# A change to a kernel

A Trainium2 kernel in raw Bass. Each change is traced through the code before it is run; then its result is given, and at the end why.

## The inputs

From the reference program:

~~~python
D_MODEL = 1024
BATCH = 1
SEQ = 512
DEPTH = 1
CHUNK = 64
CONV_W = D_MODEL
CONV_A_K = 3
LRU_W = D_MODEL
LRU_HEADS = 8
LRU_BW = LRU_W // LRU_HEADS
CONV_B_K = 4
LRU_C = 8.0
D_FF = 4 * D_MODEL
N_MOD = 6
N_IN = 3 * CONV_W + 2 * LRU_W + 2 * D_MODEL
EPS = 1e-6
SPLITS = (CONV_W, 2 * CONV_W, 3 * CONV_W, 3 * CONV_W + LRU_W,
          3 * CONV_W + 2 * LRU_W, 3 * CONV_W + 2 * LRU_W + D_MODEL)
kernel_name = "hybrid_shortconv_rglru_sandwich_adaln"
_drawn_inputs = setup_inputs
def setup_inputs(seed: int = 0) -> dict:
    key = jax.random.key(seed)
    ks = jax.random.split(key, 24)
    L, D = DEPTH, D_MODEL
    f32 = jnp.float32
    def nrm(k, shape, scale):
        return jax.random.normal(k, shape, f32) * scale
    u = jax.random.uniform(ks[15], (L, LRU_W), f32, 0.9, 0.999)
    return {
        "x": nrm(ks[0], (BATCH, SEQ, D), 1.0),
        "c": nrm(ks[1], (BATCH, D), 1.0),
        "w_mod": nrm(ks[2], (L, D, N_MOD * D), 0.5 * D ** -0.5),
        "b_mod": nrm(ks[3], (L, N_MOD * D), 0.02),
        "g_pre_mix": 1.0 + nrm(ks[4], (L, D), 0.02),
        "g_post_mix": 1.0 + nrm(ks[5], (L, D), 0.02),
        "w_in": nrm(ks[6], (L, D, N_IN), D ** -0.5),
        "conv_a_w": nrm(ks[7], (L, CONV_A_K, CONV_W), CONV_A_K ** -0.5),
        "conv_a_b": nrm(ks[8], (L, CONV_W), 0.02),
        "w_a_out": nrm(ks[9], (L, CONV_W, D), CONV_W ** -0.5),
        "conv_b_w": nrm(ks[10], (L, CONV_B_K, LRU_W), CONV_B_K ** -0.5),
        "conv_b_b": nrm(ks[11], (L, LRU_W), 0.02),
        "w_gate_r": nrm(ks[12], (L, LRU_HEADS, LRU_BW, LRU_BW), LRU_BW ** -0.5),
        "b_gate_r": nrm(ks[13], (L, LRU_W), 0.02),
        "w_gate_i": nrm(ks[14], (L, LRU_HEADS, LRU_BW, LRU_BW), LRU_BW ** -0.5),
        "b_gate_i": nrm(ks[16], (L, LRU_W), 0.02),
        "lru_lambda": jnp.log(u) - jnp.log1p(-u),
        "w_b_out": nrm(ks[17], (L, LRU_W, D), LRU_W ** -0.5),
        "w_o": nrm(ks[18], (L, D, D), D ** -0.5),
        "g_pre_mlp": 1.0 + nrm(ks[19], (L, D), 0.02),
        "g_post_mlp": 1.0 + nrm(ks[20], (L, D), 0.02),
        "w_mlp_up": nrm(ks[21], (L, D, D_FF), D ** -0.5),
        "w_mlp_down": nrm(ks[22], (L, D_FF, D), D_FF ** -0.5),
    }
def setup_inputs(seed=0):
    import zlib
    import numpy as np
    out = dict(_drawn_inputs(seed))
    spreads = {}
    factors = {'g_pre_mix': 5.911,
     'g_post_mix': 8.0,
     'conv_a_b': 64.0,
     'conv_b_b': 64.0,
     'b_gate_r': 200.0,
     'b_gate_i': 200.0,
     'g_pre_mlp': 28.139,
     'g_post_mlp': 104.964}
    for name, (base, spread) in spreads.items():
        noise = np.random.default_rng([zlib.crc32(name.encode()), seed]).standard_normal(out[name].shape)
        drawn = base * np.exp(spread * noise) if base else spread * noise
        out[name] = __import__('jax').numpy.asarray(drawn.astype(out[name].dtype))
    for name, factor in factors.items():
        out[name] = (out[name] * factor).astype(out[name].dtype)
    return out
~~~

## The kernel

This version passes the check below. Parts that the changes do not touch are left out, as marked.

~~~python
import concourse.bass as bass
from concourse import mybir
from contextlib import ExitStack
def hybrid_layer_kernel(nc, x, c, w_mod, b_mod, g_pre_mix, g_post_mix, w_in, conv_a_w, conv_a_b,
                        w_a_out, conv_b_w, conv_b_b, w_gate_r, b_gate_r, w_gate_i, b_gate_i,
                        lru_lambda, w_b_out, w_o, g_pre_mlp, g_post_mlp, w_mlp_up, w_mlp_down, out):
    f32 = mybir.dt.float32
    f32r = mybir.dt.float32r
    ALU = mybir.AluOpType
    ACT = mybir.ActivationFunctionType
    AX = mybir.AxisListType
    ds = bass.ds
    P = 128
    SEQ, D = x.shape[1], x.shape[2]
    NB = D // P
    TB = SEQ // P
    FB = w_mlp_up.shape[2] // P
    HALF = D // 2
# ... lines 19 to 21 left out
    RING = 4
# ... lines 23 to 33 left out
    DGROUPS = KHALF // GROUP
    CHUNKS = 2 * DGROUPS
    w_in_v = w_in[0].rearrange("(k p) n -> p k n", p=P)
    w_a_v = w_a_out[0].rearrange("(k p) n -> p k n", p=P)
    w_b_v = w_b_out[0].rearrange("(k p) n -> p k n", p=P)
    w_o_v = w_o[0].rearrange("(k p) n -> p k n", p=P)
    w_up_v = w_mlp_up[0].rearrange("(k p) n -> p k n", p=P)
# ... lines 41 to 46 stand in the diff
    ctx = ExitStack()
    with ctx:
        def sem(name):
            return ctx.enter_context(nc.semaphore(name))
        def sb(name, shape, dt=f32):
            return ctx.enter_context(nc.sbuf_tensor(name, shape, dt))
        ident = sb("ident", [P, P])
        ones = sb("ones", [P, P])
# ... lines 55 to 57 left out
        mcol = sb("mcol", [P, 3 * NB])
# ... lines 59 to 67 left out
        ROW = SEQ * 4
# ... lines 69 to 73 left out
        O_XS, O_HT, O_YA, O_YB, O_RING, O_RAW, O_HM, O_MB, O_MR, O_GS = [
            base + KIB * k for k in (0, 16, 48, 80, 112, 144, 160, 176, 192, 200)]
        def at(name, shape, off, dt=f32):
            return nc.alloc_sbuf_tensor_at(name, shape, dt, offset=off)
        xs = at("xs", [P, TB, D], O_XS)
        sig_b = at("sig_b", [P, NB, SEQ], O_XS)
        ht_hi = at("ht_hi", [P, NB, SEQ], O_HT, f32r)
        ht_lo = at("ht_lo", [P, NB, SEQ], O_HT + 16 * KIB, f32r)
        wo2_hi = at("wo2_hi", [P, RING, D], O_HT, f32r)
        wo2_lo = at("wo2_lo", [P, RING, D], O_HT + 16 * KIB, f32r)
# ... lines 84 to 87 left out
        hid = at("hid", [P, FB, SEQ], O_HT)
        yb_hi = at("yb_hi", [P, NB, SEQ], O_YB, f32r)
        yb_lo = at("yb_lo", [P, NB, SEQ], O_YB + 16 * KIB, f32r)
        h2_hi = at("h2_hi", [P, 2, NB, TOK], O_YB, f32r)
        h2_lo = at("h2_lo", [P, 2, NB, TOK], O_YB + 16 * KIB, f32r)
        w_hi = at("w_hi", [P, RING, D], O_RING, f32r)
        w_lo = at("w_lo", [P, RING, D], O_RING + 16 * KIB, f32r)
        raw = at("raw", [P, RING, D], O_RAW)
# ... lines 96 to 104 stand in the diff
        sig_a = at("sig_a", [P, SEQ], O_GS + ROW)
        picked = at("picked", [P, HALF // P, P], O_GS)[:, :, :]
        M0_BUFS = 14
        mod0_raw = [at(f"mod0_raw{b}", [P, 2, 2 * P], off) for b, off in
                    enumerate([O_YB + 2 * KIB * b for b in range(12)] + [O_MR + 2 * KIB * b for b in range(2)])]
        mod0 = at("mod0", [P, 2, D], O_YB + 24 * KIB)
        vrows = at("vrows", [P, P], O_MB + 12 * KIB)
        erows = at("erows", [3 * NB, P], O_MB + 12 * KIB + 512)
        crows = at("crows", [NB, P], O_MB + 13 * KIB)
        raw0 = at("raw0", [P, NB, N_FIRST * P], O_YA)
        raw0b = at("raw0b", [P, NB, 2 * P], O_YA + 24 * KIB)
        w0_hi = at("w0_hi", [P, W0_RING, N_FIRST * P], O_XS, f32r)
        w0_lo = at("w0_lo", [P, W0_RING, N_FIRST * P], O_MB, f32r)
        xc, xc_hi, xc_lo, c_sb, ca, r_t, i_t, t_t, a_t, q_t = [
            at(nm, [P, SEQ], O_YB + ROW * k, f32r if nm in ("xc_hi", "xc_lo") else f32)
# ... lines 120 to 125 left out
        y1 = at("y1", [P, D], O_HM)
        xn2 = at("xn2", [P, D], O_HM + 4 * KIB)
        junk = at("junk", [P, D], O_HM + 12 * KIB)
        junk0 = at("junk0", [P, D], O_GS)
        relu_t = at("relu_t", [P, 2, SEQ], O_GS)
        h2f = [at("h2f0", [P, NB, TOK], O_MB + 4 * KIB), at("h2f1", [P, NB, TOK], O_MR)]
        tx = at("tx", [P, 4, NB // 2 * TOK], O_HT + 16 * KIB)
        tx_hi = [at(f"tx_hi{i}", [P, NB // 2, TOK], off, f32r)
                 for i, off in enumerate((O_HM, O_HM + 4 * KIB, O_MB, O_MB + 8 * KIB))]
        tx_lo = [at(f"tx_lo{i}", [P, NB // 2, TOK], off, f32r)
                 for i, off in enumerate((O_HM + 8 * KIB, O_HM + 12 * KIB, O_MB + 4 * KIB, O_MR))]
# ... lines 137 to 160 left out
        ps = ctx.enter_context(nc.psum_tensor("ps", [P, 8, HALF], f32))
        B_R, B_I, B_T0, B_T1 = 4, 5, 6, 7
# ... lines 163 to 210 left out
        pool_in0 = sem("pool_in0")
# ... lines 212 to 242 left out
        unit_done = sem("unit_done")
        kblock_done = sem("kblock_done")
        xb_copied = sem("xb_copied")
        xc_tap = sem("xc_tap")
# ... lines 247 to 262 left out
        c_copied = sem("c_copied")
        cv_ready = sem("cv_ready")
        ca_tap = sem("ca_tap")
        ca_conv = sem("ca_conv")
        ya_f32 = sem("ya_f32")
        ya_hi_ready = sem("ya_hi_ready")
        ya_lo_ready = sem("ya_lo_ready")
        gelu_ready = sem("gelu_ready")
        yb_f32 = sem("yb_f32")
        yb_hi_ready = sem("yb_hi_ready")
        yb_lo_ready = sem("yb_lo_ready")
        siga_ready = sem("siga_ready")
# ... lines 275 to 284 stand in the diff
        bout_scaled = sem("bout_scaled")
        m_f32 = sem("m_f32")
        m_hi_ready = sem("m_hi_ready")
        m_lo_ready = sem("m_lo_ready")
        y_done = sem("y_done")
# ... lines 290 to 351 left out
        def done(n, j):
# ... lines 353 to 359 left out
        def wait(eng, semaphore, count):
            if not isinstance(count, int) or count > 0:
                eng.wait_ge(semaphore, count)
        def mm3(dst, l_hi, l_lo, r_hi, r_lo, first, last, chained=False):
            nc.tensor.matmul(dst, l_hi, r_hi, start=first, stop=False, skip_group_check=chained)
# ... lines 365 to 378 left out
        RAW_SLOTS = RING + CHUNKS
        RAW_Y = (2, 6, 0, 4, 1, 5, 3, 7)
        down_raw = [raw[:, j, :] for j in range(RING)] + [raw_y[:, j, :] for j in RAW_Y]
        down_raw_in = raw_in + rows_in[0:CHUNKS]
# ... lines 383 to 386 left out
            return 16 * turn + (raw_count(U_DOWN) if slot < RING else rows_before(slot - RING) + 16)
        def w_dn_part(upper, right, c):
            k = KHALF * upper + 2 * c
            return w_dn_v[:, k:k + 2, right * HALF:(right + 1) * HALF]
        DOWN_PART = {D_A11: (0, 0), D_A12: (1, 0), D_A22: (1, 1)}
# ... lines 392 to 397 stand in the diff
            first = {D_S1: (0, 1), D_S3: (0, 0)}
            added = {D_S1: (1, 1), D_S2: (0, 0), D_S4: (1, 0), D_S3: (0, 1)}
            before = {D_S2: D_S1, D_S4: D_S2}
            for p in SUMS:
                for c in range(CHUNKS):
                    start = w_dn_part(*first[p], c) if p in first else w_sums[SUMS.index(before[p]), c]
# ... lines 404 to 409 left out
        def wait_down(eng, p, tb):
            if tb == 0:
                eng.wait_ge(prod_done, PRODUCTS * NPAIR + p + 1)
            else:
                eng.wait_ge(unit_done, U_DOWN + CHUNKS * (p + 1))
# ... lines 415 to 434 left out
        def _(sp_eng):
            def load_unit(u, slot, src):
                wait(sp_eng, w_lo_ready, split_count(u - RING))
# ... lines 438 to 442 left out
            def load_gates(n):
                wait(sp_eng, g_lo_ready, n)
                sp_eng.dma_start(graw[:, 0, :], w_gate_r[0, ds(n, 1)].rearrange("a p j -> p (a j)")).then_inc(graw_in, 16)
                sp_eng.dma_start(graw[:, 1, :], w_gate_i[0, ds(n, 1)].rearrange("a p j -> p (a j)")).then_inc(graw_in, 16)
# ... lines 447 to 505 left out
            sp_eng.wait_ge(mod_acc, 8 * NB)
            sp_eng.dma_start(g_bc[:, 0, :], g_post_mix[0:1, :].to_broadcast([P, D])).then_inc(gbc_in, 16)
            sp_eng.dma_start(g_bc[:, 1, :], g_post_mlp[0:1, :].to_broadcast([P, D])).then_inc(gbc_in, 16)
# ... lines 509 to 517 left out
            def load_pair(n, b):
# ... lines 519 to 525 left out
                for i, (ks, col) in enumerate(((lower, f2), (upper, f2), (lower, f1), (upper, f1))):
                    sp_eng.dma_start(up_raw[:, b, i, :].rearrange("p (k n) -> p k n", k=NB // 2),
                                     w_up_v[:, ks, ds(col, P)]).then_inc(up_raw_in[b], 16)
# ... lines 529 to 548 left out
            for i in range(RAW_SLOTS, CHUNKS * PRODUCTS):
                p, c = divmod(i, CHUNKS)
                if p in SUMS and c == 0:
                    sp_eng.wait_ge(sums_in, sums_count(CHUNKS * (SUMS.index(p) + 1)))
                load_chunk(i)
            for i, t in enumerate(Z_ORDER):
                for h in range(2):
                    sp_eng.wait_ge(z_out, 2 * i + h + 1)
                    sp_eng.dma_start(out_v[:, t, h * HALF:(h + 1) * HALF],
                                     xs[:, t, h * HALF:(h + 1) * HALF]).then_inc(out_done, 16)
            sp_eng.wait_ge(out_done, 16 * 2 * TB)
        @block.gpsimd
        def _(pool):
# ... lines 562 to 565 left out
            nc.gpsimd.memset(ones[:, :], 1.0).then_inc(const_ready, 1)
            nc.gpsimd.memset(eps_t[:, :], EPS).then_inc(const_ready, 1)
            def first_units_lo(k):
                pool.wait_ge(w0_hi_ready, k + 1)
                nc.gpsimd.tensor_tensor(w0_lo[:, k % W0_RING, :], raw0[:, k, :],
                                        w0_hi[:, k % W0_RING, :].bitcast(f32), ALU.subtract).then_inc(w0_lo_ready, 1)
            def input_lo(k):
                pool.wait_ge(h_hi, k + 1)
                nc.gpsimd.tensor_tensor(ht_lo[:, k, :], xnt[:, k, :], ht_hi[:, k, :].bitcast(f32), ALU.subtract).then_inc(h_lo, 1)
# ... lines 575 to 586 left out
            nc.gpsimd.memset(cvp[:, 0:KA - 1], 0.0).then_inc(const_ready, 1)
            pieces = list(sum_pieces())
            def sum_piece(n):
                dst, start, more = pieces[n]
                wait(pool, sums_in, sums_count(n))
# ... lines 592 to 603 stand in the diff
            A = nc.scalar.activation
            def split_hi(u, slot, u_free=None):
                if u_free is None:
                    u_free = 0 if isinstance(u, int) and u < N_FIRST + RING else u - RING + 1
                wait(act, unit_done, u_free)
                act.wait_ge(raw_in[slot], raw_count(u))
                A(w_hi[:, slot, :], raw[:, slot, :], ACT.Copy).then_inc(w_hi_ready, 1)
# ... lines 611 to 615 left out
            A(c_act[:, :], ps[:, B_T0, 0:NB], ACT.Sigmoid).then_inc(sig_c, 1)
            A(ysum[:, 3 * TB - 2:3 * TB - 1], eps_t[:, 0:1], ACT.Sqrt)
            for t in range(TB):
                act.wait_ge(xr_in[t], 16)
                wait(act, x_sq, t)
                A(junk0[:, :], xs[:, t, :], ACT.Square, accum_out=stat[:, t:t + 1]).then_inc(x_sq, 1)
                act.wait_ge(x_sq, t + 1)
                A(stat[:, 4 + t:5 + t], stat[:, t:t + 1], ACT.Sqrt, scale=1.0 / D, bias=eps_t[:, 0:1]).then_inc(x_sqrt, 1)
            def first_units_hi(k):
# ... lines 625 to 627 left out
                A(w0_hi[:, k % W0_RING, :], raw0[:, k, :], ACT.Copy).then_inc(w0_hi_ready, 1)
            def modulate(k, g):
                act.wait_ge(col0_ready, col0_count(g))
                A(xnt[:, k, :], ps[:, k, :] if g == 0 else xnt[:, k, :], ACT.Identity, scale=s_mix[:, k:k + 1],
                  bias=mcol[:, k:k + 1]).then_inc(h_f32, 1)
                act.wait_ge(h_f32, k + 1)
                A(ht_hi[:, k, :], xnt[:, k, :], ACT.Copy).then_inc(h_hi, 1)
            act.wait_ge(x_tr, X_BANKS)
            for k in (4, 5, 2):
                A(xnt[:, k, :], ps[:, k, :], ACT.Copy).then_inc(xnt_ready, 1)
# ... lines 638 to 641 left out
            for k, late in X_LATE.items():
                A(xnt[:, k, :], ps[:, late, :], ACT.Copy).then_inc(xnt_ready, 1)
# ... lines 644 to 655 left out
            for i in range(2):
                A(w_hi[:, 2 + i, :].rearrange("p (k n) -> p k n", k=NB), raw0b[:, :, i * P:(i + 1) * P],
                  ACT.Copy).then_inc(w_hi_ready, 1)
            def split_gates(n):
                wait(act, gates_done, n)
                act.wait_ge(graw_in, 32 * (n + 1))
                A(g_hi[:, :, :], graw[:, :, :], ACT.Copy).then_inc(g_hi_ready, 1)
            def recurrence(n):
                act.wait_ge(gates_done, n + 1)
                bank_r, bank_i = gate_banks(n)
                A(r_t[:, :], ps[:, bank_r, :], ACT.Sigmoid, bias=cols[:, ds(C_BR + n, 1)]).then_inc(r_ready, 1)
                A(i_t[:, :], ps[:, bank_i, :], ACT.Sigmoid, bias=cols[:, ds(C_BI + n, 1)]).then_inc(i_ready, 1)
                act.wait_ge(r_ready, n + 1)
                A(t_t[:, :], r_t[:, :], ACT.Tanh, scale=k_pos[:, ds(n, 1)]).then_inc(t_ready, 1)
                A(a_t[:, :], r_t[:, :], ACT.Exp, scale=k_neg[:, ds(n, 1)]).then_inc(a_ready, 1)
# ... lines 671 to 675 left out
            def mix(n, after_xb, splits, ahead_of_ya=lambda: None):
                xb_bank = bank(n, 0)
                act.wait_ge(unit_done, done(n, 0))
                wait(act, xc_conv, 3 * n)
                A(xbp[:, KB - 1:], ps[:, xb_bank, :], ACT.Copy).then_inc(xb_copied, 1)
                wait(act, ix_ready, n)
                A(xc[:, :], ps[:, xb_bank, :], ACT.Identity, scale=cols[:, ds(C_BW + (KB - 1) * NB + n, 1)],
                  bias=cols[:, ds(C_BB + n, 1)]).then_inc(xc_tap, 1)
                first = isinstance(n, int)
                if first:
                    act.wait_ge(unit_done, done(n, 1))
                    wait(act, cv_ready, n)
                    A(c_sb[:, :], ps[:, bank(n, 1), :], ACT.Copy).then_inc(c_copied, 1)
# ... lines 689 to 691 left out
                wait(act, gates_done, n)
                act.wait_ge(xc_conv, 3 * (n + 1))
                A(xc_hi[:, :], xc[:, :], ACT.Copy).then_inc(xc_hi_ready, 1)
                split_gates(n)
                if not first:
                    act.wait_ge(unit_done, 4 * n + 2)
                    wait(act, cv_ready, n)
                    A(c_sb[:, :], ps[:, 1, :], ACT.Copy).then_inc(c_copied, 1)
                if splits[1] is not None:
                    split_hi(splits[1], splits[1] % RING if isinstance(n, int) else 1)
                act.wait_ge(cv_ready, n + 1)
                wait(act, ya_lo_ready, n)
                A(ca[:, :], cvp[:, KA - 1:], ACT.Identity, scale=cols[:, ds(C_AW + (KA - 1) * NB + n, 1)],
                  bias=cols[:, ds(C_AB + n, 1)]).then_inc(ca_tap, 1)
                if splits[2] is not None:
                    split_hi(splits[2], splits[2] % RING if isinstance(n, int) else 2)
                ahead_of_ya()
                act.wait_ge(ya_f32, n + 1)
                A(ya_hi[:, ds(n, 1), :], ca[:, None, :], ACT.Copy).then_inc(ya_hi_ready, 1)
                if splits[3] is not None:
                    split_hi(splits[3], splits[3] % RING if isinstance(n, int) else 3)
            act.wait_ge(const_ready, 6)
            act.wait_ge(sp_step, SP_STEPS + 1)
            mix(0, lambda: None, (8, None, 9, 10), lambda: recurrence(0))
            mix(1, lambda: recurrence_root(0), (None, 11, None, None))
            with act.Fori(2, NB) as n:
                split_hi(4 * n + RING, 0)
# ... lines 719 to 738 stand in the diff
                split_hi(U_GATE + 4 * n + 5, 1)
                act.wait_ge(yb_f32, n + 1)
                A(yb_hi[:, ds(n, 1), :], gel[:, None, :], ACT.Copy).then_inc(yb_hi_ready, 1)
# ... lines 742 to 761 stand in the diff
                    act.wait_ge(unit_done, U_BOUT + k + 1)
                act.wait_ge(raw_in[j], raw_count(U_WO + k))
                A((wo2_hi if k < RING else w_hi)[:, j, :], raw[:, j, :], ACT.Copy).then_inc(w_hi_ready, 1)
            for n in range(NB):
                if n in WO_FRONT:
                    w_o_hi(WO_FRONT[n])
                act.wait_ge(m_f32, n + 1)
                A(m_hi[:, n, :], hm[:, n, :], ACT.Copy).then_inc(m_hi_ready, 1)
# ... lines 770 to 774 left out
            def y_squares(t):
                if t < TB - 1:
                    act.wait_ge(y_done, t + 1)
                else:
                    act.wait_ge(unit_done, U_UP)
                for h in range(2):
                    A(junk[:, h * HALF:(h + 1) * HALF], ps[:, 2 * (t % 2) + h, :], ACT.Square,
                      accum_out=ysum[:, 2 * t + h:2 * t + h + 1]).then_inc(y_sq, 1)
                    if h == 0:
                        act.wait_ge(y_sq, 3 * t + 1)
                        A(ysum[:, 2 * TB + t:2 * TB + t + 1], ysum[:, 2 * t:2 * t + 1], ACT.Identity, scale=1.0 / D,
                          bias=eps_t[:, 0:1]).then_inc(y_sq, 1)
                act.wait_ge(y_sq, 3 * t + 3)
                A(stat[:, 12:13], ysum[:, 2 * t + 1:2 * t + 2], ACT.Sqrt, scale=1.0 / D,
# ... lines 789 to 791 left out
            for t in range(TB):
# ... lines 793 to 800 left out
                A(stat[:, 13:14], stat[:, t:t + 1], ACT.Sqrt, scale=1.0 / D, bias=eps_t[:, 0:1]).then_inc(x1_sqrt, 1)
# ... lines 802 to 806 left out
                if t == 2:
                    act.wait_ge(gm_ready, 2)
                act.wait_ge(xn2_tr, t + 1)
                for k in range(NB // 2):
                    A(h2f[t // 2][:, k, t % 2 * P:(t % 2 + 1) * P], ps[:, B_R + 2 * (t % 2), k * P:(k + 1) * P], ACT.Identity,
                      scale=s_mlp[:, k:k + 1], bias=mcol[:, NB + k:NB + k + 1]).then_inc(h2_f32, 1)
                for part, semaphore in enumerate((h2_f32, h2_f32_dve)):
                    act.wait_ge(semaphore, NB // 2 * (t + 1))
                    ks = slice(part * NB // 2, (part + 1) * NB // 2)
                    cs = slice(t % 2 * P, (t % 2 + 1) * P)
                    A(h2_hi[:, t // 2, ks, cs], h2f[t // 2][:, ks, cs], ACT.Copy).then_inc(h2_hi_ready, 1)
            def conv_hidden(j):
                act.wait_ge(unit_done, U_UP + j + 1)
                wait(act, hid_ready, j - 1)
# ... lines 821 to 823 left out
            def tx_split_hi(i, count):
                act.wait_ge(tx_f32, count)
                A(tx_hi[i][:, :, :].rearrange("p k n -> p (k n)"), tx[:, i, :], ACT.Copy).then_inc(tx_hi_ready, 1)
            def op_hi_a1(n, b):
                act.wait_ge(up_raw_in[b], 64 * (n // 2 + 1) if isinstance(n, int) else 32 * (n - b + 2))
                A(wop_hi[:, OP_A11:OP_A12 + 1, :], up_raw[:, b, 2:4, :], ACT.Copy).then_inc(wop_hi_ready, 1)
            def op_hi_s21(n):
                act.wait_ge(sums_ready, 3 * n + 2)
                A(wop_hi[:, OP_S2:OP_S1 + 1, :], sums21(n), ACT.Copy).then_inc(wop_hi_ready, 1)
            def op_hi_s34(n):
                act.wait_ge(sums_ready, 3 * n + 3)
                A(wop_hi[:, OP_S3:OP_S4 + 1, :], sums34(n), ACT.Copy).then_inc(wop_hi_ready, 1)
            def op_hi_a22(n, b):
                A(wop_hi[:, OP_A22, :], up_raw[:, b, 1, :], ACT.Copy).then_inc(wop_hi_ready, 1)
            def hidden_f1(n):
# ... lines 839 to 841 left out
                A(hid[:, ds(NCONV + 2 * n, 1), :], cf[:, 0:1, :], ACT.Square).then_inc(hid_ready, 1)
# ... lines 843 to 875 left out
            def pair(n, b, more):
                first = isinstance(n, int) and n == 0
# ... lines 878 to 974 left out
        def _(dve):
            V = nc.vector
            def f(t):
                return t.bitcast(f32)
# ... lines 979 to 1009 left out
            def accumulate(g, blocks):
                ks = GROUPS[g]
                cs = slice(ks[0] * P, (ks[-1] + 1) * P)
# ... lines 1013 to 1046 left out
            V.tensor_tensor(ht_lo[:, 0, :], xnt[:, 0, :], f(ht_hi[:, 0, :]), ALU.subtract).then_inc(h_lo, 1)
# ... lines 1048 to 1059 left out
            for i in range(2):
                dve.wait_ge(w_hi_ready, split_count(N_FIRST + i))
                V.tensor_tensor(w_lo[:, 2 + i, :].rearrange("p (k n) -> p k n", k=NB), raw0b[:, :, i * P:(i + 1) * P],
                                f(w_hi[:, 2 + i, :]).rearrange("p (k n) -> p k n", k=NB), ALU.subtract).then_inc(w_lo_ready, 1)
            def diagonal_product(src, count):
                wait(dve, diag_step, 2 * count)
                V.tensor_tensor(picked, src.rearrange("p (b j) -> p b j", j=P),
                                ident[:, None, :].to_broadcast([P, HALF // P, P]), ALU.mult).then_inc(diag_step, 1)
            def diagonal_sum(dst, count):
                dve.wait_ge(diag_step, 2 * count + 1)
                V.tensor_reduce(dst, picked, AX.X, ALU.add).then_inc(diag_step, 1)
            def recurrence_gates(n):
# ... lines 1072 to 1074 left out
                V.scalar_tensor_tensor(q_t[:, :], q_t[:, :], 1.0, t_t[:, :], ALU.add, ALU.mult).then_inc(q2_ready, 1)
            def recurrence_scan(n):
# ... lines 1077 to 1080 left out
                V.tensor_tensor_scan(hm[:, ds(n, 1), :].rearrange("p a n -> p (a n)"), a_t[:, :], i_t[:, :], 0.0, ALU.mult, ALU.add).then_inc(scan_ready, 1)
            def mix(n, after_conv, splits, ahead_of_ya=lambda: None):
                first = isinstance(n, int)
                if first:
                    dve.wait_ge(unit_done, done(n, 2))
                    dve.wait_ge(c_copied, n + 1)
                    wait(dve, ca_conv, 2 * n)
                    V.tensor_tensor(cvp[:, KA - 1:], c_sb[:, :], ps[:, bank(n, 2), :], ALU.mult).then_inc(cv_ready, 1)
                dve.wait_ge(xc_tap, n + 1)
                for k in range(KB - 1):
                    wait(dve, xc_conv, 3 * n + k)
                    V.scalar_tensor_tensor(xc[:, :], xbp[:, k:k + SEQ], cols[:, ds(C_BW + k * NB + n, 1)], xc[:, :],
                                           ALU.mult, ALU.add).then_inc(xc_conv, 1)
                after_conv()
                dve.wait_ge(xc_hi_ready, n + 1)
                wait(dve, gates_done, n)
                V.tensor_tensor(xc_lo[:, :], xc[:, :], f(xc_hi[:, :]), ALU.subtract).then_inc(xc_lo_ready, 1)
                dve.wait_ge(g_hi_ready, n + 1)
                V.tensor_tensor(g_lo[:, :, :], graw[:, :, :], f(g_hi[:, :, :]), ALU.subtract).then_inc(g_lo_ready, 1)
                if not first:
                    dve.wait_ge(unit_done, 4 * n + 3)
                    dve.wait_ge(c_copied, n + 1)
                    wait(dve, ca_tap, n)
                    V.tensor_tensor(cvp[:, KA - 1:], c_sb[:, :], ps[:, 2, :], ALU.mult).then_inc(cv_ready, 1)
                if splits[0] is not None:
                    split_lo(splits[0], splits[0] % RING)
                if splits[1] is not None:
                    split_lo(splits[1], splits[1] % RING if isinstance(n, int) else 1)
                dve.wait_ge(ca_tap, n + 1)
                for k in range(KA - 1):
                    wait(dve, ca_conv, 2 * n + k)
                    V.scalar_tensor_tensor(ca[:, :], cvp[:, k:k + SEQ], cols[:, ds(C_AW + k * NB + n, 1)], ca[:, :],
                                           ALU.mult, ALU.add).then_inc(ca_conv, 1)
                if splits[2] is not None:
                    split_lo(splits[2], splits[2] % RING if isinstance(n, int) else 2)
                dve.wait_ge(unit_done, done(n, 3))
                dve.wait_ge(ca_conv, 2 * (n + 1))
                V.tensor_tensor(ca[:, :], ca[:, :], ps[:, bank(n, 3), :], ALU.mult).then_inc(ya_f32, 1)
                ahead_of_ya()
                dve.wait_ge(ya_hi_ready, n + 1)
                V.tensor_tensor(ya_lo[:, ds(n, 1), :], ca[:, None, :], f(ya_hi[:, ds(n, 1), :]), ALU.subtract).then_inc(ya_lo_ready, 1)
                if splits[3] is not None:
                    split_lo(splits[3], splits[3] % RING if isinstance(n, int) else 3)
            mix(0, lambda: None, (8, None, 9, 10), lambda: recurrence_gates(0))
            mix(1, lambda: recurrence_scan(0), (None, 11, None, None))
            with dve.Fori(2, NB) as n:
                split_lo(4 * n + RING, 0)
                recurrence_gates(n - 1)
                mix(n, lambda: recurrence_scan(n - 1), (None,) + tuple(4 * n + RING + j for j in range(1, RING)))
# ... lines 1130 to 1140 stand in the diff
                        wait(dve, mod_acc, 8 * n + 2 * j + a)
                        V.scalar_tensor_tensor(modb[:, ds(n * HALF, HALF)], modraw[:, j % 2, a, :],
                                               c_act[:, 2 * j + a:2 * j + a + 1], modb[:, ds(n * HALF, HALF)],
                                               ALU.mult, ALU.add).then_inc(mod_acc, 1)
                mod_chunk(0)
                dve.wait_ge(gelu_ready, n + 1)
# ... lines 1147 to 1153 stand in the diff
                V.tensor_tensor(yb_lo[:, ds(n, 1), :], gel[:, None, :], f(yb_hi[:, ds(n, 1), :]), ALU.subtract).then_inc(yb_lo_ready, 1)
                mod_chunk(2)
                dve.wait_ge(unit_done, U_GATE + 4 * n + 3)
                dve.wait_ge(siga_ready, n + 1)
                V.tensor_tensor(hm[:, ds(n, 1), :], sig_a[:, None, :], ps[:, 2:3, :], ALU.mult).then_inc(m_part, 1)
# ... lines 1159 to 1189 stand in the diff
                                           ALU.add, ALU.mult).then_inc(colf_ready, 1)
                dve.wait_ge(m_hi_ready, n + 1)
                V.tensor_tensor(m_lo[:, n, :], hm[:, n, :], f(m_hi[:, n, :]), ALU.subtract).then_inc(m_lo_ready, 1)
                if n < RING:
                    split_lo(U_BOUT + n + RING, n)
                if n in WO_BACK:
                    w_o_lo(WO_BACK[n])
            def sum_13(n, b):
                dve.wait_ge(up_raw_in[b], 64 * (n // 2 + 1) if isinstance(n, int) else 32 * (n - b + 2))
                V.tensor_tensor(sums13(n), up_raw[:, b, 1:3, :],
                                up_raw[:, b, 0:1, :].to_broadcast([P, 2, QUAD]), ALU.add).then_inc(sums_ready, 1)
            def sum_2(n, b):
                dve.wait_ge(sums_ready, 3 * n + 1)
                V.tensor_tensor(sums21(n)[:, 0, :], sums21(n)[:, 1, :], up_raw[:, b, 2, :], ALU.add).then_inc(sums_ready, 1)
            def sum_4(n, b):
                dve.wait_ge(sums_ready, 3 * n + 2)
# ... lines 1206 to 1214 stand in the diff
                                    modb[:, h * HALF:(h + 1) * HALF], ALU.mult).then_inc(y_gained, 1)
                dve.wait_ge(y_sqrt, t + 1)
                V.reciprocal(stat[:, 14:15], stat[:, 12:13]).then_inc(y_rstd, 1)
                dve.wait_ge(y_rstd, t + 1)
                dve.wait_ge(y_gained, 2 * t + 2)
                dve.wait_ge(xr_in[t], 32)
                V.scalar_tensor_tensor(xs[:, t, :], y1[:, :], stat[:, 14:15], xs[:, t, :], ALU.mult, ALU.add).then_inc(x1_ready, 1)
# ... lines 1222 to 1228 left out
                wait(dve, xn2_tr, t)
# ... lines 1230 to 1237 left out
                cs = slice(t % 2 * P, (t % 2 + 1) * P)
                for k in range(NB // 2, NB):
                    V.tensor_scalar(h2f[t // 2][:, k, cs], ps[:, B_I + 2 * (t % 2), (k - NB // 2) * P:(k - NB // 2 + 1) * P],
                                    s_mlp[:, k:k + 1], mcol[:, NB + k:NB + k + 1], ALU.mult, ALU.add).then_inc(h2_f32_dve, 1)
                if t == TB - 1:
                    sum_4(0, 0)
                for part in range(2):
                    dve.wait_ge(h2_hi_ready, 2 * t + part + 1)
                    ks = slice(part * NB // 2, (part + 1) * NB // 2)
                    V.tensor_tensor(h2_lo[:, t // 2, ks, cs], h2f[t // 2][:, ks, cs], f(h2_hi[:, t // 2, ks, cs]),
                                    ALU.subtract).then_inc(h2_lo_ready, 1)
            b11, b21, b12, b22 = [h2f[half][:, part * NB // 2:(part + 1) * NB // 2, :].rearrange("p k n -> p (k n)")
                                  for half in range(2) for part in range(2)]
            def tx_split_lo(i, count):
                dve.wait_ge(tx_hi_ready, count)
                V.tensor_tensor(tx_lo[i][:, :, :].rearrange("p k n -> p (k n)"), tx[:, i, :],
                                f(tx_hi[i][:, :, :]).rearrange("p k n -> p (k n)"), ALU.subtract).then_inc(tx_lo_ready, 1)
            def op_lo_a1(n, b):
                dve.wait_ge(wop_hi_ready, SPLITS * n + 1)
                V.tensor_tensor(wop_lo[:, OP_A11:OP_A12 + 1, :], up_raw[:, b, 2:4, :], f(wop_hi[:, OP_A11:OP_A12 + 1, :]),
                                ALU.subtract).then_inc(wop_lo_ready, 1)
            def op_lo_s21(n):
                dve.wait_ge(wop_hi_ready, SPLITS * n + 2)
                V.tensor_tensor(wop_lo[:, OP_S2:OP_S1 + 1, :], sums21(n), f(wop_hi[:, OP_S2:OP_S1 + 1, :]),
                                ALU.subtract).then_inc(wop_lo_ready, 1)
            def op_lo_s34(n):
                dve.wait_ge(wop_hi_ready, SPLITS * n + 3)
                V.tensor_tensor(wop_lo[:, OP_S3:OP_S4 + 1, :], sums34(n), f(wop_hi[:, OP_S3:OP_S4 + 1, :]),
                                ALU.subtract).then_inc(wop_lo_ready, 1)
            def op_lo_a22(n, b):
                dve.wait_ge(wop_hi_ready, SPLITS * n + 4)
                V.tensor_tensor(wop_lo[:, OP_A22, :], up_raw[:, b, 1, :], f(wop_hi[:, OP_A22, :]),
                                ALU.subtract).then_inc(wop_lo_ready, 1)
            def pair(n, b, more):
# ... lines 1272 to 1281 left out
                wait(dve, cf1_relu, n)
                wait(dve, hid_ready, NCONV + 2 * n - 1)
                V.tensor_tensor(cf[:, 0, 0:TOK], p1_sb[:, :], ps[:, R3[b], 0:TOK], ALU.add).then_inc(c11_ready, 1)
# ... lines 1285 to 1289 left out
                wait(dve, cf2_relu, 2 * n)
                V.tensor_tensor(c22_sb[:, :], p5_sb[:, :], ps[:, R1[b], 0:TOK], ALU.add).then_inc(c22_ready, 1)
# ... lines 1292 to 1298 left out
                V.tensor_tensor(cf[:, 0, TOK:SEQ], u2_sb[:, :], ps[:, R2[b], 0:TOK], ALU.add).then_inc(c12_ready, 1)
            def split_lo_down(i):
                dve.wait_ge(w_hi_ready, split_count(U_DOWN + i))
                V.tensor_tensor(w_lo[:, i % RING, :], down_raw[i % RAW_SLOTS], f(w_hi[:, i % RING, :]), ALU.subtract).then_inc(w_lo_ready, 1)
# ... lines 1303 to 1344 left out
            def z_gain(t, h, src):
                cs = slice(h * HALF, (h + 1) * HALF)
                V.tensor_tensor(y2[:, t % 2, cs], src, modb[:, 3 * D + h * HALF:3 * D + (h + 1) * HALF],
                                ALU.mult).then_inc(y_gained, 1)
            def z_rows(t, gained):
# ... lines 1350 to 1353 left out
                for h in range(2):
                    cs = slice(h * HALF, (h + 1) * HALF)
# ... lines 1356 to 1389 left out
        def _(pe):
# ... lines 1391 to 1426 left out
            nc.tensor.transpose(ps[:, B_T0, P:P + NEARLY], erows[:, :], ident[0:NEARLY, 0:NEARLY]).then_inc(cols_sum, 1)
# ... lines 1428 to 1450 left out
            for k in range(NB):
                pe.wait_ge(w0_lo_ready, k + 1)
                pe.wait_ge(h_lo, k + 1)
                for i, (j, col, n) in enumerate(FIRST_UNITS):
# ... lines 1455 to 1462 left out
                    cs = slice(col * P, (col + 1) * P)
                    last = mm3(ps[:, bank(n, j), :], w0_hi[:, k % W0_RING, cs], w0_lo[:, k % W0_RING, cs],
                               ht_hi[:, k, :], ht_lo[:, k, :], k == 0, k == NB - 1)
                    if k == NB - 1:
                        last.then_inc(unit_done, 1)
# ... lines 1468 to 1471 left out
            def gates(n):
                pe.wait_ge(xc_lo_ready, n + 1)
                pe.wait_ge(g_lo_ready, n + 1)
                bank_r, bank_i = gate_banks(n)
                if isinstance(n, int) and n < 2:
                    pe.wait_ge(c_copied, n + 1)
                    pe.wait_ge(cv_ready, n + 1)
                else:
                    pe.wait_ge(r_ready, n)
                mm3(ps[:, bank_r, :], g_hi[:, 0, :], g_lo[:, 0, :], xc_hi[:, :], xc_lo[:, :], True, True)
                if not isinstance(n, int) or n >= 2:
                    pe.wait_ge(i_ready, n)
                mm3(ps[:, bank_i, :], g_hi[:, 1, :], g_lo[:, 1, :], xc_hi[:, :], xc_lo[:, :], True, True).then_inc(gates_done, 1)
            def mix(n):
                pe.wait_ge(xc_tap, n)
                column_unit(4 * n, 0, ht_hi, ht_lo, 0)
                gates(n - 1)
                pe.wait_ge(c_copied, n)
                column_unit(4 * n + 1, 1, ht_hi, ht_lo, 1)
                pe.wait_ge(cv_ready, n)
                column_unit(4 * n + 2, 2, ht_hi, ht_lo, 2)
                pe.wait_ge(ya_f32, n)
                column_unit(4 * n + 3, 3, ht_hi, ht_lo, 3)
            gates(0)
            column_unit(N_FIRST + 1, 3, ht_hi, ht_lo, bank(1, 3))
            pe.wait_ge(xc_tap, 1)
            column_unit(8, 0, ht_hi, ht_lo, 0)
            pe.wait_ge(r_ready, 1)
            column_unit(9, 1, ht_hi, ht_lo, 1)
            gates(1)
            pe.wait_ge(i_ready, 1)
            column_unit(10, 2, ht_hi, ht_lo, 2)
            pe.wait_ge(xc_tap, 2)
# ... lines 1505 to 1511 stand in the diff
                after_g()
                pe.wait_ge(bank_sems[1], n + before)
                column_unit(u + 1, 1, ht_hi, ht_lo, 1)
# ... lines 1515 to 1537 stand in the diff
                    column_unit(U_BOUT + RING * q + j, j, yb_hi, yb_lo, j)
            TR_AFTER = 5
            def transposes(t):
                pe.wait_ge(xn2_ready, t + 1)
                if t >= 2:
# ... lines 1543 to 1548 left out
            for t in range(TB):
# ... lines 1550 to 1554 left out
                for k in order:
# ... lines 1556 to 1559 left out
                    for h in range(2):
                        cs = slice(h * HALF, (h + 1) * HALF)
                        last = mm3(ps[:, 2 * (t % 2) + h, :], m_hi[:, k, t * P:(t + 1) * P], m_lo[:, k, t * P:(t + 1) * P],
                                   wh[:, k % RING, cs], wl[:, k % RING, cs], k == order[0], k == order[-1])
                    if t == TB - 1:
                        last.then_inc(unit_done, 1)
# ... lines 1566 to 1569 left out
            def up_first(j, half, halfway=lambda: None):
                pe.wait_ge(w_lo_ready, split_count(U_UP + j))
                for k in range(NB):
                    if k % (NB // 2) == 0:
                        pe.wait_ge(h2_lo_ready, 4 * half + 3 + k // (NB // 2))
# ... lines 1575 to 1581 left out
                if half == 1:
                    last.then_inc(unit_done, 1)
# ... lines 1584 to 1590 left out
            def product(op, x_hi, x_lo, bank, opens, closes):
                for k in range(NB // 2):
                    cs = slice(k * P, (k + 1) * P)
# ... lines 1594 to 1599 left out
            def pair(n, b, more):
                first = isinstance(n, int) and n == 0
                pe.wait_ge(wop_lo_ready, SPLITS * n + 1)
                wait(pe, cf2_relu, 2 * n - 3)
# ... lines 1604 to 1606 left out
                wait(pe, c11_ready, n - 1)
# ... lines 1608 to 1613 left out
                wait(pe, c12_ready, n - 1)
# ... lines 1615 to 1628 left out
            def down(a, tb, ks):
                p, g = divmod(a, DGROUPS)
                for k in ks:
# ... lines 1632 to 1634 left out
                    cs = slice(k % 2 * HALF, (k % 2 + 1) * HALF)
# ... lines 1636 to 1683 left out
~~~

## The check

Each version is built for the chip and then run in the instruction-level simulator with its race detector on. The run must end, and the outputs must be finite and agree with the reference within bounds. A version can fail by a data race, a semaphore race, a deadlock, NaN or inf, wrong values, a read of memory that it has not written, or a refusal by the build. The simulator fills memory that was never written with NaN and refuses most reads of bytes that still belong to an earlier tile.

## Change 1, to the kernel above

~~~diff
--- before.py
+++ after.py
@@ -41,6 +41,7 @@
     w_dn_v = w_mlp_down[0].rearrange("(k p) n -> p k n", p=P)
     w_mod_v = w_mod[0].rearrange("(k p) n -> p k n", p=P)
     w_sums = nc.dram_tensor("w_dn_sums", (4, CHUNKS, P, 2, HALF), f32, kind="Internal").ap()
+    mod_row = nc.dram_tensor("mod_row", (1, 4 * D), f32, kind="Internal").ap()
     x_v = x[0].rearrange("(t p) d -> p t d", p=P)
     out_v = out[0].rearrange("(t p) d -> p t d", p=P)
     COL_B, COL_C, COL_V, COL_XB, COL_G, COL_UA, COL_UB = [j * D for j in range(7)]
@@ -96,9 +97,6 @@
         xnt = at("xnt", [P, NB, SEQ], O_HM)
         hm = at("hm", [P, NB, SEQ], O_HM)
         modb = at("modb", [P, 4 * D], O_MB)
-        modb_lo = at("modb_lo", [P, 4 * D], O_MB, f32r)
-        modb_hi = at("modb_hi", [P, HALF], O_XS + (NB - 1) * ROW, f32r)
-        modb_hi_last = at("modb_hi_last", [P, HALF], O_HT, f32r)
         modraw = at("modraw", [P, 2, 2, HALF], O_MR)
         g_bc = at("g_bc", [P, 2, D], O_MR)
         gel = at("gel", [P, SEQ], O_GS)
@@ -275,10 +273,6 @@
         m_part = sem("m_part")
         sigb_ready = sem("sigb_ready")
         mod_acc = sem("mod_acc")
-        mod_hi_ready = sem("mod_hi_ready")
-        mod_lo_ready = sem("mod_lo_ready")
-        mod_sum = sem("mod_sum")
-        mod_copied = sem("mod_copied")
         diag_step = sem("diag_step")
         colf_ready = sem("colf_ready")
         gm_ready = sem("gm_ready")
@@ -392,6 +386,10 @@
         def chunk_rows(i):
             p, c = divmod(i, CHUNKS)
             return w_sums[SUMS.index(p), c] if p in SUMS else w_dn_part(*DOWN_PART[p], c)
+        TREE = (P // 2, P // 4, P // 8, P // 16, P // 32, P // 64, P // 128)
+        MOD_PARTS = ((0, 3 * D, 6), (3 * D, 4 * D, NB))
+        def mod_count(i):
+            return 16 * (1 + (i + 1) * (len(TREE) + 2))
         def sums_count(n):
             return 32 * n
         def sum_pieces():
@@ -592,12 +590,33 @@
                 pool.dma_start(dst, start).then_inc(sums_in, 16)
                 pool.wait_ge(sums_in, sums_count(n) + 16)
                 pool.dma_start(dst, more, accum_op=ALU.add).then_inc(sums_in, 16)
+            for n in range(CHUNKS):
+                if n == 0:
+                    pool.wait_ge(unit_done, 8)
+                sum_piece(n)
             for i in range(4):
                 pool.wait_ge(unit_done, 4 * NB // 2 + 4 * i)
                 nc.gpsimd.memset(modb[:, i * D:(i + 1) * D], 0.0).then_inc(zeromb_ready, 1)
             pool.wait_ge(zeromb_ready, 4)
             pool.dma_start(modb[0:1, :], b_mod[0:1, 2 * D:6 * D]).then_inc(pool_in0, 16)
-            for n in range(len(pieces)):
+            def mod_rows(i):
+                first, end, blocks = MOD_PARTS[i]
+                cs = slice(first, end)
+                pool.wait_ge(mod_acc, 8 * blocks)
+                done = 16 * (1 + i * (len(TREE) + 2))
+                for half in TREE:
+                    pool.dma_start(modb[0:half, cs], modb[half:2 * half, cs], accum_op=ALU.add,
+                                   max_dma_last_dim=4 * D).then_inc(pool_in0, 16)
+                    done += 16
+                    pool.wait_ge(pool_in0, done)
+                pool.dma_start(mod_row[0:1, cs], modb[0:1, cs]).then_inc(pool_in0, 16)
+                pool.wait_ge(pool_in0, done + 16)
+                pool.dma_start(modb[:, cs], mod_row[0:1, cs].to_broadcast([P, end - first])).then_inc(pool_in0, 16)
+            MOD_AT = CHUNKS + 11
+            for n in range(CHUNKS, len(pieces)):
+                if n == MOD_AT:
+                    mod_rows(0)
+                    mod_rows(1)
                 sum_piece(n)
         @block.scalar
         def _(act):
@@ -719,20 +738,11 @@
                 recurrence(n - 1)
                 mix(n, lambda: recurrence_root(n - 1), (None,) + tuple(4 * n + RING + j for j in range(1, RING)))
             recurrence(NB - 1)
-            def mod_hi(n, hi):
-                A(hi[:, :], modb[:, ds(n * HALF, HALF)], ACT.Copy).then_inc(mod_hi_ready, 1)
-            def mod_columns(n):
-                A(modb[:, ds(n * HALF, HALF)], ps[:, B_T0, :], ACT.Copy).then_inc(mod_copied, 1)
             def gate(n):
-                later = not isinstance(n, int)
                 act.wait_ge(unit_done, U_GATE + 4 * n + 1)
                 wait(act, yb_lo_ready, n)
                 A(gel[:, :], ps[:, 0, :], ACT.Gelu_apprx_tanh).then_inc(gelu_ready, 1)
-                if later:
-                    act.wait_ge(mod_acc, 8 * n)
                 split_hi(U_GATE + 4 * n + 4, 0)
-                if later:
-                    mod_hi(n - 1, modb_hi)
                 act.wait_ge(unit_done, U_GATE + 4 * n + 2)
                 wait(act, m_part, n)
                 A(sig_a[:, :], ps[:, 1, :], ACT.Sigmoid).then_inc(siga_ready, 1)
@@ -742,20 +752,12 @@
                 split_hi(U_GATE + 4 * n + 6, 2)
                 act.wait_ge(unit_done, U_GATE + 4 * n + 4)
                 A(sig_b[:, ds(n, 1), :], ps[:, 3:4, :], ACT.Sigmoid).then_inc(sigb_ready, 1)
-                if later:
-                    act.wait_ge(mod_sum, n)
                 split_hi(U_GATE + 4 * n + 7, 3)
-                if later:
-                    mod_columns(n - 1)
             recurrence_root(NB - 1)
             act.wait_ge(scan_ready, NB)
             gate(0)
             with act.Fori(1, NB) as n:
                 gate(n)
-            act.wait_ge(mod_acc, 8 * NB)
-            mod_hi(NB - 1, modb_hi_last)
-            act.wait_ge(mod_sum, NB)
-            mod_columns(NB - 1)
             def w_o_hi(k):
                 j = k % RING
                 if k >= RING:
@@ -1130,11 +1132,7 @@
             recurrence_gates(NB - 1)
             recurrence_scan(NB - 1)
             dve.wait_ge(pool_in0, 16)
-            def mod_lo(n, hi):
-                dve.wait_ge(mod_hi_ready, n + 1)
-                V.tensor_tensor(modb_lo[:, ds(n * HALF, HALF)], modb[:, ds(n * HALF, HALF)], f(hi[:, :]),
-                                ALU.subtract).then_inc(mod_lo_ready, 1)
-            def gate(n, after_g):
+            def gate(n):
                 def mod_chunk(j):
                     dve.wait_ge(modraw_in[j % 2], 16 * (2 * n + j // 2 + 1))
                     for a in range(2):
@@ -1147,7 +1145,6 @@
                 dve.wait_ge(scan_ready, n + 1)
                 V.tensor_tensor(gel[:, None, :], gel[:, None, :], hm[:, ds(n, 1), :], ALU.mult).then_inc(yb_f32, 1)
                 split_lo(U_GATE + 4 * n + 4, 0)
-                after_g()
                 mod_chunk(1)
                 split_lo(U_GATE + 4 * n + 5, 1)
                 dve.wait_ge(yb_hi_ready, n + 1)
@@ -1159,31 +1156,31 @@
                 split_lo(U_GATE + 4 * n + 6, 2)
                 mod_chunk(3)
                 split_lo(U_GATE + 4 * n + 7, 3)
-            gate(0, lambda: None)
+            gate(0)
             with dve.Fori(1, NB) as n:
-                gate(n, lambda: mod_lo(n - 1, modb_hi))
-            mod_lo(NB - 1, modb_hi_last)
+                gate(n)
             def w_o_lo(k):
                 j = k % RING
                 dve.wait_ge(w_hi_ready, wo_count(k))
                 hi, lo = (wo2_hi, wo2_lo) if k < RING else (w_hi, w_lo)
                 V.tensor_tensor(lo[:, j, :], raw[:, j, :], f(hi[:, j, :]), ALU.subtract).then_inc(w_lo_ready, 1)
+            DIAGONALS = range(2, 2 + RING)
             for n in range(NB):
                 dve.wait_ge(unit_done, U_BOUT + n + 1)
                 dve.wait_ge(sigb_ready, n + 1)
                 V.tensor_tensor(sig_b[:, n, :], sig_b[:, n, :], ps[:, n % RING, :], ALU.mult).then_inc(bout_scaled, 1)
-                if n < RING:
-                    dve.wait_ge(mod_copied, 6)
-                    diagonal_product(modb[:, D + n * HALF:D + (n + 1) * HALF], n)
-                else:
+                if n >= RING:
                     w_o_lo(WO_FRONT[n])
+                if n in DIAGONALS:
+                    i = n - DIAGONALS[0]
+                    dve.wait_ge(pool_in0, mod_count(0))
+                    diagonal_product(modb[:, D + i * HALF:D + (i + 1) * HALF], i)
                 dve.wait_ge(bout_scaled, n + 1)
                 V.tensor_tensor(hm[:, n, :], hm[:, n, :], sig_b[:, n, :], ALU.add).then_inc(m_f32, 1)
-                if n < RING:
-                    diagonal_sum(mcol[:, NB + 4 * n:NB + 4 * n + 4], n)
-                elif n == RING:
+                if n in DIAGONALS:
+                    diagonal_sum(mcol[:, NB + 4 * i:NB + 4 * i + 4], i)
+                elif n == DIAGONALS[-1] + 1:
                     dve.wait_ge(gbc_in, 32)
-                    dve.wait_ge(mod_copied, 8)
                     V.tensor_tensor(modb[:, 0:D], modb[:, 0:D], g_bc[:, 0, :], ALU.mult).then_inc(gm_ready, 1)
                     dve.wait_ge(diag_step, 2 * RING)
                     V.scalar_tensor_tensor(s_mlp[:, :], mcol[:, 2 * NB:3 * NB], 1.0, cols[:, C_GM:C_GM + NB],
@@ -1206,9 +1203,11 @@
                 V.tensor_tensor(sums34(n)[:, 1, :], sums21(n)[:, 0, :], up_raw[:, b, 3, :], ALU.add).then_inc(sums_ready, 1)
             w_o_lo(NB - 1)
             dve.wait_ge(gm_ready, 1)
-            V.tensor_tensor(modb[:, 3 * D:4 * D], modb[:, 3 * D:4 * D], g_bc[:, 1, :], ALU.mult).then_inc(gm_ready, 1)
             dve.wait_ge(m_lo_ready, NB)
             for t in range(TB):
+                if t == 1:
+                    dve.wait_ge(pool_in0, mod_count(1))
+                    V.tensor_tensor(modb[:, 3 * D:4 * D], modb[:, 3 * D:4 * D], g_bc[:, 1, :], ALU.mult).then_inc(gm_ready, 1)
                 for h in range(2):
                     dve.wait_ge(y_sq, 3 * t + 2 * h + 1)
                     V.tensor_tensor(y1[:, h * HALF:(h + 1) * HALF], ps[:, 2 * (t % 2) + h, :],
@@ -1505,7 +1504,7 @@
             column_unit(11, 3, ht_hi, ht_lo, 3)
             with pe.Fori(3, NB) as n:
                 mix(n)
-            def gate(n, bank_sems, before, after_g, after_a):
+            def gate(n, bank_sems, before, after_g):
                 u = U_GATE + 4 * n
                 pe.wait_ge(bank_sems[0], n + before)
                 column_unit(u, 0, ht_hi, ht_lo, 0)
@@ -1515,23 +1514,15 @@
                 pe.wait_ge(bank_sems[2], n + before)
                 pe.wait_ge(ya_lo_ready, NB)
                 column_unit(u + 2, 2, ya_hi, ya_lo, 2)
-                after_a()
                 pe.wait_ge(bank_sems[3], n + before)
                 column_unit(u + 3, 3, ht_hi, ht_lo, 3)
-            def mod_columns(n, hi):
-                pe.wait_ge(mod_lo_ready, n + 1)
-                wait(pe, mod_copied, n)
-                nc.tensor.matmul(ps[:, B_T0, :], ones[:, :].bitcast(f32r), hi[:, :], start=True, stop=False)
-                nc.tensor.matmul(ps[:, B_T0, :], ones[:, :].bitcast(f32r), modb_lo[:, ds(n * HALF, HALF)], start=False, stop=True).then_inc(mod_sum, 1)
-            gate(0, (xc_tap, c_copied, cv_ready, ya_f32), NB, lambda: gates(NB - 1), lambda: None)
+            gate(0, (xc_tap, c_copied, cv_ready, ya_f32), NB, lambda: gates(NB - 1))
             with pe.Fori(1, NB) as n:
-                gate(n, (gelu_ready, siga_ready, m_part, sigb_ready), 0, lambda: None, lambda: mod_columns(n - 1, modb_hi))
+                gate(n, (gelu_ready, siga_ready, m_part, sigb_ready), 0, lambda: None)
             pe.wait_ge(yb_lo_ready, NB)
             for j, bank_sem in enumerate((gelu_ready, siga_ready, m_part, sigb_ready)):
                 pe.wait_ge(bank_sem, NB)
                 column_unit(U_BOUT + j, j, yb_hi, yb_lo, j)
-                if j == 0:
-                    mod_columns(NB - 1, modb_hi_last)
             with pe.Fori(1, NB // RING) as q:
                 for j in range(RING):
                     pe.wait_ge(bout_scaled, RING * (q - 1) + j + 1)
~~~

### Trace

1. The diff by hunk:
   - DRAM tensor `mod_row` (1, 4D) is added.
   - Views `modb_lo`, `modb_hi` and `modb_hi_last` go.
   - Semaphores `mod_hi_ready`, `mod_lo_ready`, `mod_sum` and `mod_copied` go.
   - `TREE`, `MOD_PARTS` and `mod_count` are added.
   - Pool: the first `CHUNKS` sum pieces move ahead of the `modb` memsets. `mod_rows(0)` and `mod_rows(1)` run before piece `CHUNKS + 11`, on `pool_in0`.
   - ACT: `mod_hi`, `mod_columns` and their `mod_acc`/`mod_sum` waits go.
   - DVE: `mod_lo` goes, the diagonals move to n = 2..5, the gm product over `modb[:, 0:D]` moves to n = 6, and the `3D:4D` product moves to t = 1.
   - PE: the ones-matmuls into bank 6 go.

2. Pool's early pieces. `pool.wait_ge(unit_done, 8)` gates the first one. Each piece serialises itself with `wait(pool, sums_in, sums_count(n))` and `sums_count(n) + 16`. Could this hold up the memsets for ever? Pieces wait only on `sums_in`, which their own DMAs raise, so pool reaches the memsets. DVE's `dve.wait_ge(pool_in0, 16)` is then met.

3. Tree data. TREE is 64, 32, 16, 8, 4, 2, 1. Trip one adds rows 64..127 into rows 0..63, and the last adds row 1 into row 0. Source and destination partitions are disjoint in each trip, and each trip ends with `pool.wait_ge(pool_in0, done)`. Accumulating is a GpSimd-issued DMA, which the engine allows. `b_mod` sits in row 0 only, so row 0 ends as column sum plus bias, which is what the ones-matmul gave on every partition.

4. Inputs to the tree. Part 0 covers columns 0..3071, which are blocks 0..5 of 512; `mod_acc` at 8·6 = 48 covers them. Part 1 covers 3072..4095 and waits for 64. While part 0 is reduced DVE may still write blocks 6 and 7, which are other columns. Those bytes do not meet.

5. Row write and broadcast. After trip seven `done` is 128. The write to `mod_row` raises to 144, and `pool.wait_ge(pool_in0, done + 16)` waits for 144, so the broadcast reads written DRAM. The broadcast of part 0 raises to 160. `mod_count(0)` = 16·(1 + 9) = 160, so the constant matches. Part 1 starts from `done` = 16·10 = 160, and `mod_count(1)` = 304 is the sum of everything.

6. What is in flight around 160? After the broadcast of part 0, `mod_rows(0)` ends without a wait. `mod_rows(1)` runs `pool.wait_ge(mod_acc, 64)`, a DVE count that says nothing about the broadcast. It then issues `modb[0:64, 3D:4D] += modb[64:128, 3D:4D]` with another +16 on `pool_in0`. Only afterwards comes the wait for 176. So from 144 two DMAs, broadcast 0 and tree trip 0 of part 1, can both be raising the same semaphore.

7. Does the consumer wait inside that window? DVE at n = 2 runs `dve.wait_ge(pool_in0, mod_count(0))`, that is 160, then `diagonal_product(modb[:, D + i * HALF:...], i)`. The value 160 can be 144 + 16 from the broadcast, 144 + 16 from the tree, or a mixture such as 8 + 8. The Trainium skill's DMA page states that two DMAs through one engine are not ordered in their writes, and that two in flight on one semaphore let a later one's increments fill an earlier one's count. Is there a line that closes it? DVE reaches n = 2 after its own `mod_acc` of 64, the same event that lets pool issue the tree, so it does not separate the two. The 176 wait is on pool only, and no DVE wait on pool's progress beyond it precedes the read. The window is open.

8. Consequence. If the tree's increments come first, DVE reads `modb[:, D:]` before the broadcast has landed, and so would `modb[:, 0:D]` at n = 6. The wait at 160 is met by increments that do not identify the broadcast. The wait at 176 needs both DMAs whole, so pool is safe; 304 likewise.

9. Removed waits on ACT. The `mod_sum` wait had also kept `modb_hi_last` at O_HT apart from `wo2_hi`; that view is gone. `wo2_hi` and `wo2_lo` overlay `ht_hi` and `ht_lo`, whose last gate reader is unit u + 3 of gate 7. ACT still runs `act.wait_ge(unit_done, U_GATE + 4 * n + 4)` there before `w_o_hi`, and DVE follows through `w_hi_ready`. `modraw` is overwritten by `g_bc` only after `sp_eng.wait_ge(mod_acc, 8 * NB)`.

10. Diagonals. `picked` lies over `gel` at O_GS. `gel`'s last readers are ACT's `yb_hi` copy, covered by `yb_hi_ready`, and DVE's own `yb_lo`; PE's `yb_lo_ready` wait of NB precedes the output units that DVE waits for. Trips n = 2..5 give i = 0..3 and columns D..3D, and `diag_step` reaches 8, matching `2 * RING`. At n = 6 `gbc_in` 32 is the total of two loads.

11. The `3D:4D` product at t = 1. It reads `g_bc[:, 1, :]` at O_MR, which `h2f1` later overwrites. ACT's `act.wait_ge(gm_ready, 2)` at t = 2 precedes its `h2f[1]` writes, and DVE's own come at t = 2 as well. `h2f0` spans O_MB + 4 to 12 KiB, clear of columns 3D..4D at 12 to 16 KiB. Could waiting for 304 deadlock? Pool needs only `mod_acc` and its own DMAs, so it arrives.

12. PE. Bank 6 loses the ones-matmuls and the two gate signatures match their calls. Nothing printed reads the removed semaphores.

13. Weighing. Arithmetic, layout and progress hold. The one fault is the shared `pool_in0` at 160: part 0's broadcast and part 1's first tree DMA are unordered and both can satisfy DVE's wait. It is present by structure, whichever lands first, and the stale `modb` read is only its effect on some schedules. The forecast is therefore a report of a semaphore race. The remaining doubt is whether the detector takes same-queue completions as ordered.

Verdict before the run: it fails with a semaphore race (chance of passing: 22 in 100).

### Result

The version failed with a semaphore race.

~~~text
SemaphoreRace: DVE (I-2564) waits for semaphore $137 pool_in0 >= 160, which can be met by Pool (I-839) (incremented it to 32), Pool (I-841) (incremented it to 48), Pool (I-843) (incremented it to 64), Pool (I-845) (incremented it to 80), Pool (I-847) (incremented it to 96), Pool (I-849) (incremented it to 112), Pool (I-851) (incremented it to 128), Pool (I-853) (incremented it to 144), Pool (I-855) (incremented it to 160) and also by Pool (I-839) (incremented it to 32), Pool (I-841) (incremented it to 48), Pool (I-843) (incremented it to 64), Pool (I-845) (incremented it to 80), Pool (I-847) (incremented it to 96), Pool (I-849) (incremented it to 112), Pool (I-851) (incremented it to 128), Pool (I-853) (incremented it to 144), Pool (I-855) (incremented it to 160), Pool (I-857) (incremented it to 176), Pool (I-859) (incremented it to 192), Pool (I-861) (incremented it to 208), Pool (I-863
~~~

## Trying a fix

Steps 6 and 7 found this fault. In the message, which is cut, `I-855` is part 0's broadcast reaching 160, and `I-857` is part 1's first tree DMA reaching 176. A repair must order `I-857` after the full 160, which a Pool wait between the two calls does.

~~~diff
--- before.py
+++ after.py
@@ -617,4 +617,5 @@
                 if n == MOD_AT:
                     mod_rows(0)
+                    pool.wait_ge(pool_in0, mod_count(0))
                     mod_rows(1)
                 sum_piece(n)
~~~

All increments above 160 then follow the nine counted after the bias load, so DVE's wait can be met only with the broadcast landed. The count is 16 for the bias load plus nine times 16, so Pool cannot stall on it. The wait at 16 precedes the `mod_acc` increments that release the tree, and nothing follows 304. What remains is a second fault in the moved products or in left-out lines, which looks unlikely. Chance of passing: 86 in 100.

The patched version passed the check.

The run confirms that the Pool wait for 160 between the two calls removes the reported race and that no other fault stops the check; the patched version was not run on a chip. The patch cures the fault. It gives up the overlap of part 0's broadcast with part 1's first tree DMA. The try says that a repair must order `I-857` after the full 160, which is too strict: ordering it after DVE's wait for 160 would also do. So would a separate semaphore for part 1, with its counts adjusted.

## Why change 1 failed

The rule behind the message is that increments beyond those that a wait counts must be ordered after the wait, or after the increments that it counted. Before the change, `pool_in0` carried one printed DMA, the bias load, and the diagonals waited on `mod_copied` instead.

A chip could be harmed (not run): the Trainium skill's DMA page says that two DMAs in flight on one semaphore can fill a wait early, so `diagonal_product` could read `modb` before the broadcast.

The trace in hindsight. The forecast was right, and for the real cause. Steps 6 and 7 decided it, and they hold. The arithmetic of step 5 holds on recount.

The result settles step 13's doubt: the checker does not take the order of the two DMAs on Pool as an order of their increments. The failing run does not settle the layout and progress claims of steps 9 to 12, though the patched version keeps those lines and passed. Step 11 uses `TOK`, whose definition is left out.

To carry over. When one semaphore counts a chain of DMAs and another engine waits for a middle value, check that the next DMA on the same semaphore is ordered either after the increments that make up that value, as by a wait on the issuing engine, or after the other engine's wait. The bias load's 16 is safe in the second way. Check this also across the end of a helper called twice.
